# A change to a kernel

A Trainium2 kernel in Tile. Each change is traced through the code before it is run; then its result is given, and at the end why.

## The inputs

From the reference program:

~~~python
D_MODEL = 1024
BATCH = 1
SEQ = 512
DEPTH = 2
N_BRANCH = 4
MIX_W = D_MODEL // N_BRANCH
HEAD_DIM = 64
CONV_A_K = 31
NA_HEADS = MIX_W // HEAD_DIM
NA_ROWS = 8
NA_COLS = 16
GRID_W = 64
DIL_HEADS = MIX_W // HEAD_DIM
DIL_PAIRS = ((128, 1), (512, 4), (2048, 16))
SWA_Q_HEADS = MIX_W // HEAD_DIM
SWA_KV_HEADS = SWA_Q_HEADS // 2
SWA_WINDOW = 128
Q_BLOCK = 128
ROPE_THETA = 500000.0
ROPE_DIMS = HEAD_DIM // 4
D_FF = 2816
FFN_CONV_K = 3
EPS = 1e-6
NEG_INF = -1e30
IN_SIZES = (
    N_BRANCH * D_MODEL,
    2 * MIX_W,
    3 * NA_HEADS * HEAD_DIM,
    3 * DIL_HEADS * HEAD_DIM,
    SWA_Q_HEADS * HEAD_DIM,
    2 * SWA_KV_HEADS * HEAD_DIM,
)
N_IN = sum(IN_SIZES)
IN_SPLITS = [int(s) for s in np.cumsum(IN_SIZES)[:-1]]
kernel_name = 'hybrid_gated_parallel_encoder'
_drawn_inputs = setup_inputs
def setup_inputs(seed: int = 0) -> dict:
    key = jax.random.key(seed)
    ks = jax.random.split(key, 24)
    f32 = jnp.float32
    def nrm(k, shape, scale):
        return jax.random.normal(k, shape, f32) * scale
    def gain(k, shape):
        return 1.0 + 0.02 * jax.random.normal(k, shape, f32)
    return {
        'x': nrm(ks[0], (BATCH, SEQ, D_MODEL), 1.0),
        'g_mix': gain(ks[1], (DEPTH, D_MODEL)),
        'w_in': nrm(ks[2], (DEPTH, D_MODEL, N_IN), D_MODEL ** -0.5),
        'gate_b': nrm(ks[3], (DEPTH, N_BRANCH, D_MODEL), 0.01),
        'a_conv_w': nrm(ks[4], (DEPTH, CONV_A_K, MIX_W), CONV_A_K ** -0.5),
        'a_conv_b': nrm(ks[5], (DEPTH, MIX_W), 0.01),
        'a_ln_g': gain(ks[6], (DEPTH, MIX_W)),
        'a_ln_b': nrm(ks[7], (DEPTH, MIX_W), 0.01),
        'na_qn': gain(ks[8], (DEPTH, HEAD_DIM)),
        'na_kn': gain(ks[9], (DEPTH, HEAD_DIM)),
        'na_rpb': nrm(ks[10], (DEPTH, NA_HEADS, 2 * NA_ROWS - 1, 2 * NA_COLS - 1), 0.1),
        'dil_qn': gain(ks[11], (DEPTH, HEAD_DIM)),
        'dil_kn': gain(ks[12], (DEPTH, HEAD_DIM)),
        'swa_qn': gain(ks[13], (DEPTH, HEAD_DIM)),
        'swa_kn': gain(ks[14], (DEPTH, HEAD_DIM)),
        'swa_sink': nrm(ks[15], (DEPTH, SWA_Q_HEADS), 1.0),
        'w_branch': nrm(ks[16], (DEPTH, N_BRANCH, MIX_W, D_MODEL), MIX_W ** -0.5),
        'w_out': nrm(ks[17], (DEPTH, D_MODEL, D_MODEL), D_MODEL ** -0.5),
        'g_ffn': gain(ks[18], (DEPTH, D_MODEL)),
        'w_up': nrm(ks[19], (DEPTH, D_MODEL, 2 * D_FF), D_MODEL ** -0.5),
        'ffn_conv_w': nrm(ks[20], (DEPTH, FFN_CONV_K, 2 * D_FF), FFN_CONV_K ** -0.5),
        'ffn_conv_b': nrm(ks[21], (DEPTH, 2 * D_FF), 0.01),
        'w_down': nrm(ks[22], (DEPTH, D_FF, D_MODEL), D_FF ** -0.5),
    }
def setup_inputs(seed=0):
    import zlib
    import numpy as np
    out = dict(_drawn_inputs(seed))
    spreads = {}
    factors = {'g_mix': 4.214,
     'gate_b': 8.0,
     'a_conv_b': 5.786,
     'a_ln_g': 4.534,
     'a_ln_b': 8.0,
     'na_qn': 8.0,
     'na_kn': 8.0,
     'na_rpb': 5.194,
     'dil_qn': 8.0,
     'dil_kn': 8.0,
     'swa_qn': 8.0,
     'swa_kn': 8.0,
     'swa_sink': 8.0,
     'g_ffn': 2.801,
     'ffn_conv_b': 5.59}
    for name, (base, spread) in spreads.items():
        noise = np.random.default_rng([zlib.crc32(name.encode()), seed]).standard_normal(out[name].shape)
        drawn = base * np.exp(spread * noise) if base else spread * noise
        out[name] = __import__('jax').numpy.asarray(drawn.astype(out[name].dtype))
    for name, factor in factors.items():
        out[name] = (out[name] * factor).astype(out[name].dtype)
    return out
~~~

## The kernel

This version passes the check below. Parts that the changes do not touch are left out, as marked.

~~~python
from contextlib import ExitStack
from itertools import chain
import numpy as np
import concourse.bass as bass
from concourse import mybir
F32 = mybir.dt.float32
F32R = mybir.dt.float32r
I32 = mybir.dt.int32
AF = mybir.ActivationFunctionType
ALU = mybir.AluOpType
AX = mybir.AxisListType
PSUM = bass.MemoryType.PSUM
P = 128
L = 2
D = 1024
S = 512
KT = D // P
NB = S // P
DFF = 2816
# ... lines 20 to 26 stand in the diff
    for i, g in enumerate(SEVEN):
        for n, at in (('A11', 0), ('S3', 4), ('A22', 6), ('S2', 8), ('A12', 9), ('S1', 10), ('S4', 12)):
            slots[7 * i + at] = ('seven', g, n)
    steps = [w for g in range(SEVEN[0]) for w in whole(g)]
    after = [w for g in range(SEVEN[-1] + 1, NP2) for w in whole(g)]
# ... lines 32 to 38 stand in the diff
MIX = (0, 1, 4, 5, 2, 3, 6, 7)
EARLY = (15, 16, 17, 18, 19, 20)
EPS = 1e-6
BIG = 1e30
EB = 4
LAG = 3
FIRST = 4000
_PAR = {}
_npar = 0
for _n, _w in (('g_mix', 8), ('g_ffn', 8), ('gate_b', 32), ('a_conv_w', 62), ('a_conv_b', 2), ('ln_g', 2),
# ... lines 49 to 52 left out
C_ID, C_ONE, C_COS, C_SIN, C_DIL, C_SWA = 0, 128, 136, 200, 264, 1160
NCST = 1544
NRES = C_DIL
WARM = 18
PHASE = 24
PHASES = [tuple(range(j, min(j + 2, NP2))) for j in range(0, NP2, 2)]
ORDER = (1, 2, 3, 0)
COL_A, COL_NA, COL_DIL, COL_SWA = 4096, 4608, 5376, 6144
def weight_units():
# ... lines 62 to 69 left out
    for n in ORDER[:3]:
        for d in range(8):
            units.append(('in_d', n * D + d * P, 1024))
# ... lines 73 to 78 left out
    for g in range(NP2):
        if g in SEVEN:
# ... lines 81 to 89 left out
def pack_weights(w_in, w_branch, w_out, w_up, w_down):
    out = np.empty((L, WLEN), np.float32)
    for l in range(L):
        off = 0
        for kind, a, n in UNITS:
# ... lines 95 to 103 left out
            elif kind == 'quarter':
                g, r, c = a
                if g in ('ga', 'gb'):
                    src = w_in[l][:, ORDER[3] * D:(ORDER[3] + 1) * D].reshape(4, 2, P, 2, 2, 2, P)
# ... lines 108 to 175 left out
class Trunk:
# ... lines 177 to 180 left out
    def weights(self, upto, ahead=3000, parts=1, queue=None):
        nc = self.nc
        while self.w_emitted < min(upto, len(self.w_list)):
# ... lines 184 to 189 left out
            with self.tc.high_priority(offset=ahead):
                self.w_fast = (self.w_fast + 1) % 4 if n == 0 else 0
                if n == 0 and self.w_fast in (3, 0):
                    raw = self.fp.tile([P, 1024], F32, name="w_raw", tag="w_more", bufs=2)
                else:
                    raw = self.wpool.tile([P, 1024], F32, name="w_raw", tag="w_raw", bufs=2)
                hi = self.wpool.tile([P, 1024], F32R, name="w_hi", tag="w_hi", bufs=3)
                lo = self.wpool.tile([P, 1024], F32R, name="w_lo", tag="w_lo", bufs=3)
                src = pieces()
                n = sum(p.shape[1] for p in src)
                if len(src) == 1:
                    cut = [slice(i * n // parts, (i + 1) * n // parts) for i in range(parts)]
# ... lines 202 to 206 left out
                for i in range(parts):
                    s = slice(i * n // parts, (i + 1) * n // parts)
                    w = nc.scalar.activation(hi[:, s], raw[:, s], AF.Copy)
                    self.first_hi = self.first_hi or w
                    nc.vector.tensor_tensor(lo[:, s], raw[:, s], hi[:, s].bitcast(F32), ALU.subtract)
            self.w_ready.append((hi, lo))
# ... lines 213 to 217 left out
    def mm(self):
        return self.psum.tile([P, 512], F32, name="mm", tag="mm", bufs=4)
    def aux(self):
        return self.psum.tile([P, 512], F32, name="aux", tag="aux", bufs=4)
    def prod(self, ps, wh, wl, xh, xl, start, stop):
        mm = self.nc.tensor.matmul
        mm(ps, lhsT=wh, rhs=xh, start=start, stop=False)
        mm(ps, lhsT=wh, rhs=xl, start=False, stop=False)
        self.last_mm = mm(ps, lhsT=wl, rhs=xh, start=False, stop=stop)
# ... lines 227 to 233 left out
        return self.tc.high_priority(offset=FIRST)
    def block(self, ps):
        hi, lo = self.unit()
        for k in range(KT):
            s = slice(k * P, (k + 1) * P)
            self.prod(ps, hi[:, s], lo[:, s], self.Xh[k], self.Xl[k], k == 0, k == KT - 1)
            if k == KT // 2 - 1:
                self.tick()
    def rsqrt(self, pool, x, shape, y):
        self.newton(x, pool.tile(shape, I32, name="rs_i", tag="rs_i", bufs=2),
                    pool.tile(shape, F32, name="rs_q", tag="rs_q", bufs=2), y)
    def newton(self, x, ii, q, y):
        v = self.nc.vector
        v.tensor_single_scalar(ii, x.bitcast(I32), 1, ALU.logical_shift_right)
        v.tensor_scalar(y.bitcast(I32), ii, -1.0, float(0x5f3759df), ALU.mult, ALU.add)
        for _ in range(3):
            v.scalar_tensor_tensor(q, y, -0.5, y, ALU.mult, ALU.mult)
            v.tensor_tensor(q, q, x, ALU.mult)
            v.scalar_tensor_tensor(y, q, 1.5, y, ALU.add, ALU.mult)
    def par(self, name, i, rows=slice(None)):
        c = _PAR[name] + i
        return self.prm[rows, c:c + 1]
    def start_norm(self, g):
        self.gains = lambda d: self.par(g, d)
        self.sqacc = self.norm.tile([P, S + PHASE], F32, name="sqacc", tag="RB", bufs=1)[:, :S]
        self.Xh, self.Xl = [], []
    def norm_tile(self, d, xn, pool, lead=False):
        nc = self.nc
        g = self.gains(d)
        xh = self.xpool.tile([P, S], F32R, name=f"xh{d}", tag=f"xh{d}", bufs=1)
        xl = self.xpool.tile([P, S], F32R, name=f"xl{d}", tag=f"xl{d}", bufs=1)
        if lead:
            nc.vector.tensor_scalar(xh[:, :256], xn[:, :256], g, None, ALU.mult)
            nc.scalar.activation(xh[:, 256:], xn[:, 256:], AF.Copy, scale=g)
        else:
            nc.scalar.activation(xh, xn, AF.Copy, scale=g)
        nc.vector.scalar_tensor_tensor(xl, xn, g, xh.bitcast(F32), ALU.mult, ALU.subtract)
        self.Xh.append(xh)
        self.Xl.append(xl)
        if d == 0:
            with self.tc.issue_after(self.first_hi.ins):
                nc.scalar.activation(self.sqacc, xn, AF.Square)
        else:
            sq = pool.tile([P, S], F32, name="sq", tag=self.sq_tag, bufs=2)
            nc.scalar.activation(sq, xn, AF.Square)
            nc.vector.tensor_tensor(self.sqacc, self.sqacc, sq, ALU.add)
    def broadcast_norm(self):
        nc = self.nc
# ... lines 282 to 302 stand in the diff
        nc = self.nc
        sqacc = self.sqacc
        self.rstd = self.norm.tile([P, NB], F32, name="rstd", tag="rstd", bufs=2)
        rstd = self.rstd
        def work():
            for _ in range(delay):
                yield
            ps = self.mm()
            for b in range(NB):
                nc.tensor.matmul(ps[:, b:b + 1], lhsT=sqacc[:, b * P:(b + 1) * P],
                                 rhs=self.cst[:, C_ONE:C_ONE + 1], start=True, stop=True)
            with self.first():
                v = self.norm.tile([P, NB], F32, name="ms", tag="ms", bufs=2)
                nc.vector.tensor_scalar(v, ps[:, 0:NB], 1.0 / D, EPS, ALU.mult, ALU.add)
                self.rsqrt(self.norm, v, [P, NB], rstd)
            row = self.dram.tile([S], F32, name="row", tag="row", bufs=2)
            nc.gpsimd.dma_start(row.rearrange("(p b) -> p b", p=P), rstd)
            for _ in range(mid):
                yield
            raw = self.scratch()
            nc.gpsimd.dma_start(raw, row.unsqueeze(0).broadcast_to([P, S]))
            for _ in range(later):
                yield
            self.RB = self.norm.tile([P, S + PHASE], F32, name="RB", tag="RB", bufs=1)[:, :S]
            nc.scalar.activation(self.RB.rearrange("q (b p) -> q b p", b=NB),
                                 raw.rearrange("q (p b) -> q b p", b=NB), AF.Copy)
            yield
        self.side.append(work())
    def glu(self):
        nc = self.nc
        for j in range(2):
# ... lines 334 to 336 left out
            ps = self.mm()
            self.block(ps)
            t = self.gp.tile([P, S], F32, name="t1", tag="t1", bufs=2)
            nc.vector.tensor_tensor(t, ps, self.RB, ALU.mult)
            th = self.gp.tile([P, S], F32, name="th", tag="th", bufs=3)
            nc.scalar.activation(th, t, AF.Tanh, scale=0.5)
            self.tick()
            ps = self.mm()
            self.block(ps)
            a = self.gp.tile([P, S], F32, name="t1", tag="t1", bufs=2)
            nc.vector.scalar_tensor_tensor(a, ps, 0.5, self.RB, ALU.mult, ALU.mult)
# ... lines 348 to 350 left out
    def conv(self):
# ... lines 352 to 354 left out
        for j in range(2):
            u = self.glu_u[j]
            acc = self.gp.tile([P, 542], F32, name="cv", tag="cv", bufs=4)[:, :S]
            w = lambda t: self.par('a_conv_w', j * 31 + t)
            v.tensor_scalar(acc, u[:, 0:S], w(0), self.par('a_conv_b', j), ALU.mult, ALU.add)
            for t in range(1, 31):
                self.after_mm(v.scalar_tensor_tensor(acc, u[:, t:t + S], w(t), acc, ALU.mult, ALU.add))
                if t % 5 != 2:
                    yield
            accs.append(acc)
        while not self.closing:
            yield
        mv = self.norm.tile([P, NB, 2], F32, name="mv", tag="mv", bufs=1)
        st = self.norm.tile([P, NB, 6], F32, name="bst", tag="bst", bufs=1)
        pss = []
        for h in range(2):
            ps = self.mm()
            for b in range(2):
                for j in range(2):
                    tb = 2 * h + b
                    nc.tensor.transpose(out=ps[:, (b * 2 + j) * P:(b * 2 + j + 1) * P],
                                        in_=accs[j][:, tb * P:(tb + 1) * P], identity=self.ident)
# ... lines 377 to 379 left out
            pss.append(ps)
        ve = self.norm.tile([P, NB], F32, name="ms", tag="ms", bufs=2)
        v.tensor_scalar(ve, mv[:, :, 1], 1.0, EPS, ALU.mult, ALU.add)
        r = self.norm.tile([P, NB], F32, name="rln", tag="rln", bufs=1)
        self.rsqrt(self.norm, ve, [P, NB], r)
        yield
# ... lines 386 to 413 left out
    def token_major(self, evac, banks=None):
        pss = [(banks or self.mm)() for _ in range(NB)]
        mm = self.nc.tensor.matmul
# ... lines 417 to 421 left out
        for k in range(KT - 2):
            if k % 2 == 0:
                hi, lo = self.unit()
# ... lines 425 to 427 left out
        hi, lo = self.unit()
# ... lines 429 to 437 left out
    def qk_stats(self, Q, nq, nk, rope):
# ... lines 439 to 441 left out
        ss = self.ap.tile([P, NB, 16], F32, name="ss", tag="ss", bufs=2)[:, :, :8]
# ... lines 443 to 468 left out
    def qk_norm(self, Q, nq, nk, gcol):
# ... lines 470 to 473 left out
        halves = (slice(0, 64), slice(64, 128))
# ... lines 475 to 487 left out
        steps = [[] for _ in range(4)]
# ... lines 489 to 539 left out
    def project_v(self, Vn, Vd):
        vn = self.ap.tile([P, 2, 2, 4, P], F32R, name="pt", tag="pt", bufs=2)
        turn = self.dram.tile([S // 8, 8, 4 * P], F32, name="turn", tag="turn", bufs=1)
# ... lines 543 to 580 left out
    def beside(self, g):
        done = []
        def work():
            yield from g
            done.append(True)
# ... lines 586 to 590 left out
    def attention(self, kind, V, yi):
# ... lines 592 to 654 left out
        def values(h, hf):
# ... lines 656 to 661 left out
            for n, (kb, qs) in enumerate(kbs):
# ... lines 663 to 674 left out
            with self.first():
                nc.scalar.activation(tmp, po[64:128, :256], AF.Copy)
                v.tensor_tensor(rows, two(po[0:64, :256]), two(tmp), ALU.add)
                v.tensor_tensor(rows, two(po[0:64, 256:]), rows, ALU.add)
            if h % 2 == 1 and hf == 1:
# ... lines 680 to 684 left out
                nc.scalar.activation(oh, s_, AF.Copy)
                v.tensor_tensor(ol, s_, oh.bitcast(F32), ALU.subtract)
        items = [(h, i) for h in range(4) for i in pairs[0] + pairs[1]]
        es, n = {}, len(items)
        for t in range(n + LAG + 2):
# ... lines 690 to 698 left out
            yield 'free' if t == n - 2 else None
    def gates(self, n, blocks=range(8)):
# ... lines 701 to 705 left out
        for d in blocks:
            ps = self.mm()
            self.block(ps)
            t1 = self.gp.tile([P, S], F32, name="t1", tag="t1", bufs=2)
            v.tensor_tensor(t1, ps, self.RB, ALU.mult)
            th = self.gp.tile([P, S], F32, name="th", tag="th", bufs=3)
            nc.scalar.activation(th, t1, AF.Tanh, scale=0.5, bias=self.gbh[:, n * 8 + d:n * 8 + d + 1])
# ... lines 713 to 721 left out
    def gate_forms(self):
# ... lines 723 to 725 left out
        def work():
            xs = []
            def load(j):
                x = self.op.tile([P, 1024], F32, name="xf", tag=f"mh{j}", bufs=1)
                for e in range(2):
                    self.paced(nc.gpsimd.dma_start(x[:, e * S:(e + 1) * S], self.xres[2 * j + e]))
                xs.append(x)
            load(0)
            yield
            for j in range(4):
                x = xs[j]
                if j < 3:
                    load(j + 1)
                for e in range(2):
                    s = slice(e * S, (e + 1) * S)
                    nc.scalar.activation(x[:, s], x[:, s], AF.Copy, scale=self.par('g_mix', 2 * j + e))
                yield
                b11, b12, b21, b22 = (x[:, n * 256:(n + 1) * 256] for n in range(4))
                t = self.op.tile([P, 1024], F32, name="forms", tag=f"ml{j % 2}", bufs=1)
                t1, t2, t3, t4 = (t[:, n * 256:(n + 1) * 256] for n in range(4))
                v.tensor_tensor(t3, b12, b22, ALU.subtract)
# ... lines 747 to 753 stand in the diff
                yield
        self.side.append(work())
    def gate_x(self, n, j):
        form = {'S1': 0, 'S2': 1, 'S3': 2, 'A22': 3}.get(n)
        if form is not None:
            return [t[:, form * 256:(form + 1) * 256] for t in self.gforms[j]]
        k, h = {'A11': (0, 0), 'A12': (1, 0), 'S4': (1, 1)}[n]
        return [t[2 * j + k][:, h * 256:(h + 1) * 256] for t in (self.Xh, self.Xl)]
    def gate_unit(self, g, n):
        b = g, {'S3': 'B', 'A22': 'B', 'A12': 'C'}.get(n, 'A')
        start = n in ('S3', 'A11', 'A12')
        if start:
            self.banks[b] = self.mm() if n == 'A12' else self.aux()
        ps = self.banks[b]
        hi, lo = self.unit()
        for e in range(2):
            o = ps[:, e * 256:(e + 1) * 256]
            for j in range(4):
                s = slice((2 * j + e) * P, (2 * j + e + 1) * P)
                xh, xl = self.gate_x(n, j)
                for i, (w, x) in enumerate(((hi, xh), (hi, xl), (lo, xh))):
# ... lines 775 to 778 left out
    def gate_done(self, g, n, ps):
        nc = self.nc
        v = nc.vector
        if n in ('A11', 'S3', 'S2'):
            tag, bufs = ("th", 3) if n == 'S2' else ("t1", 2) if n == 'A11' else ("xn", 2)
            t = self.svs[g, n] = (self.op if n == 'S3' else self.gp).tile([P, S], F32, name="sv", tag=tag, bufs=bufs)
            with self.first():
                nc.scalar.activation(t, ps, AF.Copy)
        if n == 'S2':
            r, h = 1, 0
            v.tensor_tensor(t, self.banks[g, 'B'], t, ALU.subtract)
# ... lines 790 to 792 left out
        elif n == 'S1':
            r, h, t = 1, 1, self.svs[g, 'S3']
            with self.first():
                v.tensor_tensor(t, t, ps, ALU.subtract)
# ... lines 797 to 801 left out
        cols = slice(h * 256, (h + 1) * 256)
        half = self.RB[:, cols].unsqueeze(1).broadcast_to([P, 2, 256])
        v.tensor_tensor(two(t), two(ps if n == 'S4' else t), half, ALU.mult)
        for e in range(2):
# ... lines 806 to 812 left out
            nc.scalar.activation(self.ths[d][:, cols], t[:, e * 256:(e + 1) * 256], AF.Tanh, scale=0.5,
                                 bias=self.gbh[:, c:c + 1])
    def last_gate(self):
        self.banks, self.svs, self.ths = {}, {}, [None] * 8
        self.MH = [None] * 8
        for i, (g, n) in enumerate(GATE_STEPS):
            self.gate_unit(g, n)
            if i in (11, 13):
                bu = self.unit()
                for q, d in enumerate(MIX[:4] if i == 11 else MIX[4:]):
                    self.branch(ORDER[3], d, bu, self.ths[d], q)
    def branch(self, n, d, bu, th, q=None):
        nc = self.nc
        v = nc.vector
        while self.Y[n] is None:
            self.tick()
        yh, yl = self.Y[n]
        q = d % 4 if q is None else q
        ps = self.mm()
        for k in range(2):
            s = slice((q * 2 + k) * P, (q * 2 + k + 1) * P)
# ... lines 834 to 840 left out
        t = self.gp.tile([P, S], F32, name="t1", tag="t1", bufs=2)
        v.scalar_tensor_tensor(t, th, 1.0, ps, ALU.add, ALU.mult)
        (v if n == ORDER[3] or n == ORDER[2] and d >= 4 else nc.gpsimd).tensor_tensor(m, m, t, ALU.add)
        if n == ORDER[3]:
# ... lines 845 to 847 left out
            nc.scalar.activation(mh, m, AF.Copy, scale=0.5)
            v.scalar_tensor_tensor(ml, m, 0.5, mh.bitcast(F32), ALU.mult, ALU.subtract)
            self.MH[d] = mh, ml
    def tick(self):
        for g in list(self.side):
            with self.tc.issue_after(self.last_mm.ins):
                r = next(g, 'end')
            if r == 'end':
                self.side.remove(g)
            if r in ('end', 'free') and g is self.head:
                self.head = None
                self.activate()
        self.served += self.pace
        while self.slow and self.served >= 0:
            us = next(self.slow[0], None)
            if us is None:
# ... lines 864 to 866 left out
        return bool(self.side)
    def activate(self):
        if self.head is None and self.waiting:
            self.head = self.waiting.pop(0)
            self.side.append(self.head)
# ... lines 872 to 874 left out
    def finish(self, g):
        while g in self.side or g in self.waiting:
            self.tick()
    def load_res(self, d, pool, tag="xr"):
        xr = pool.tile([P, S], F32, name="xr", tag=tag, bufs=2 if tag == "xr" else 1)
        self.nc.sync.dma_start(xr, self.xres[d])
        return xr
    def update(self, d, ps, pool, xr=None):
        nc = self.nc
        xr = xr or self.load_res(d, pool)
        xn = pool.tile([P, S], F32, name="xn", tag="xn", bufs=2)
# ... lines 886 to 923 stand in the diff
            return [t[:, form * 256:(form + 1) * 256] for t in self.forms[j]]
        k, h = {'A11': (0, 0), 'A12': (1, 0), 'S4': (1, 1)}[n]
        return [t[2 * j + k][:, h * 256:(h + 1) * 256] for t in (self.Xh, self.Xl)]
    def seven(self, g, n):
        nc = self.nc
        v = nc.vector
# ... lines 930 to 932 left out
        if start:
            st[bank] = self.mm() if bank == 'C' else self.aux()
        ps = st[bank]
        hi, lo = self.unit()
        for e in range(2):
            o = ps[:, e * 256:(e + 1) * 256]
            for j in range(4):
                s = slice((2 * j + e) * P, (2 * j + e + 1) * P)
                xh, xl = self.seven_x(n, j)
                for i, (w, x) in enumerate(((hi, xh), (hi, xl), (lo, xh))):
# ... lines 943 to 948 left out
        half = lambda h: self.RB[:, h * 256:(h + 1) * 256].unsqueeze(1).broadcast_to([P, 2, 256])
        place = lambda r, h: self.U[1 - r][:, :, 1 + h * 256:257 + h * 256]
        tags = {'A11': 0, 'S3': 2, 'S2': 4}
        if n in tags:
            st[n] = self.fp.tile([P, S], F32, name="sv", tag=f"e{tags[n] + g % 2}", bufs=1)
            with self.first():
                nc.scalar.activation(st[n], ps, AF.Copy)
        if n == 'S2':
            t = st['S2']
            v.tensor_tensor(t, st['B'], t, ALU.subtract)
# ... lines 959 to 962 left out
            v.tensor_tensor(place(0, 0), two(t), half(0), ALU.mult)
        elif n == 'S1':
            t = st['S3']
            with self.first():
                v.tensor_tensor(t, t, ps, ALU.subtract)
            v.tensor_tensor(place(1, 1), two(t), half(1), ALU.mult)
# ... lines 969 to 974 stand in the diff
    def conv_part(self, i, s):
        nc = self.nc
        v = nc.vector
        c = i + s * NF
        u = self.U[s][:, i % 2]
        y = self.fp.tile([P, S], F32, name=f"cy{s}", tag=f"cy{s}", bufs=2)
        w = lambda t: self.par('ffn_conv_w', c * 3 + t)
        nc.scalar.activation(y, u[:, 1:513], AF.Identity, scale=w(1), bias=self.par('ffn_conv_b', c))
        v.scalar_tensor_tensor(y, u[:, 0:512], w(0), y, ALU.mult, ALU.add)
        v.scalar_tensor_tensor(y, u[:, 2:514], w(2), y, ALU.mult, ALU.add)
        if s == 0:
            si = self.fp.tile([P, S], F32, name="fth", tag="fth", bufs=2)
# ... lines 987 to 991 left out
        if i % 2 == 0:
            self.fpair = self.fp.tile([P, 1024], F32, name="f", tag=f"fp{i // 2}", bufs=1)
# ... lines 994 to 998 left out
    def ffn(self, l, last):
        nc = self.nc
        v = nc.vector
        self.U = []
        for i in range(2):
            u = self.conv_tile(f"U{i}")
            nc.gpsimd.memset(u[:, :, 0:1], 0.0)
# ... lines 1006 to 1012 stand in the diff
            if kind == 'seven':
                self.seven(a, b)
                continue
            if kind == 'free':
                ps = held.pop((a, b))
            else:
                ps = self.mm()
                self.block(ps)
                self.tick()
            if kind == 'held':
                held[a, b] = ps
            else:
                v.tensor_tensor(self.U[b][:, a % 2, 1:513], ps, self.RB, ALU.mult)
# ... lines 1026 to 1031 left out
    def turn_res(self, d):
        nc = self.nc
        xr = self.fp.tile([P, S], F32, name="xr", tag="xr", bufs=2)
        nc.sync.dma_start(xr, self.xres[d])
        xn = self.fp.tile([P, S], F32, name="xn", tag="xn", bufs=2)
        nc.vector.transpose(xn, xr)
        rows = self.resT.rearrange("(i a) c -> a i c", a=32)
        for q in range(4):
            nc.sync.dma_start(rows[:, :, d * P + 32 * q:d * P + 32 * q + 32],
                              xn[32 * q:32 * q + 32].rearrange("a (i b) -> a i b", b=32))
# ... lines 1042 to 1055 left out
    def seven_unit(self, l, g, n):
        nc = self.nc
        q = lambda r, c: self.quarters[l][g, r - 1, c - 1]
        if n[0] == 'A':
            if n == 'A11':
                pool, tag = (self.op, "chain") if g in ('ga', 'gb') else (self.fp, "w_more")
                raw = pool.tile([P, 1024], F32, name="chain", tag=tag, bufs=2)
            else:
                raw = self.wpool.tile([P, 1024], F32, name="w_raw", tag="w_raw", bufs=2)
            nc.sync.dma_start(raw, q(int(n[1]), int(n[2])))
            self.raws[g, n] = raw
        else:
            raw = self.raws[g, 'A22' if n == 'S1' else 'A11']
        hi = self.wpool.tile([P, 1024], F32R, name="w_hi", tag="w_hi", bufs=3)
        lo = self.wpool.tile([P, 1024], F32R, name="w_lo", tag="w_lo", bufs=3)
        nc.scalar.activation(hi, raw, AF.Copy)
        nc.vector.tensor_tensor(lo, raw, hi.bitcast(F32), ALU.subtract)
# ... lines 1073 to 1075 left out
        return hi, lo
    def weight_sums(self, l):
        add = lambda *a, **k: self.paced(self.nc.gpsimd.dma_start(*a, **k))
# ... lines 1079 to 1087 left out
        b11, b12, b21, b22 = range(4)
        for d, s in ((s3, b12), (s1, b11)):
            for part, t, src in items:
                add(part(t, d), part(src, s))
                yield 9
        for d, s in ((s3, b11), (s1, b21)):
            for part, t, src in items:
                add(part(t, d), part(src, s), accum_op=ALU.add)
                yield 9
        for d, b, s in ((s2, s3, b21), (s4, s2, b22)):
            for part, t, src in items:
                add(part(t, d), part(t, b))
                yield 9
            for part, t, src in items:
                add(part(t, d), part(src, s), accum_op=ALU.add)
                yield 9
    def pair_tags(self, j):
        x = [f"x{n}{d}" for d in range(KT) for n in 'hl']
        late = [(f"lt{n // 2}", n % 2) for n in range(10)]
        hi = [f"fh{2 * j}", f"fh{2 * j + 1}"] if j < len(EARLY) else x[2 * (j - len(EARLY)):][:2]
        lo = ["lo", "lo"] if j == 0 else [(f"fp{j - 1}", 0), (f"fp{j - 1}", 1)]
        a = (["e0", "e1"], ["e2", "e3"], ["e4", "e5"], late[0:2], late[2:4], late[4:6],
             ["xr", "xr"], ["xn", "xn"], ["cy0", "cy0"], ["cy1", "cy1"], x[10:12])[j]
        s4 = (late[6:8], late[8:10], ["e6", "e7"], x[12:14], x[14:16], ["t3", "t2"])[j // 2]
        return hi + lo + a + s4
    def conv_tile(self, tag):
        shape = [P, 2, 514 + 56 * (tag == 'U1')] if tag[0] == 'U' else [P, S]
        return self.fp.tile(shape, F32, name=tag, tag=tag, bufs=1 if tag[0] == 'U' else 2)
    def split_pair(self, F, j, got):
        nc = self.nc
        v = nc.vector
        fi, fk = F[2 * j:2 * j + 2]
        def tile(t):
# ... lines 1121 to 1129 stand in the diff
        if j % 2 == 0:
            got['b'] = [tile(t) for t in tags[6:]]
        lo, hi = slice(0, 256), slice(256, 512)
        bh, bl = (t[:, (lo, hi)[j % 2]] for t in got['b'])
        a = self.fp.tile([P, S], F32, name="sum", tag="xr" if j < len(EARLY) else "fth", bufs=2)
        def split(h, l, x):
            nc.scalar.activation(h, x, AF.Copy)
            v.tensor_tensor(l, x, h.bitcast(F32), ALU.subtract)
        v.tensor_tensor(a[:, lo], fi[:, hi], fk[:, hi], ALU.subtract)
        v.tensor_tensor(fi[:, hi], fi[:, lo], fi[:, hi], ALU.subtract)
        v.tensor_tensor(a[:, hi], a[:, lo], fi[:, lo], ALU.subtract)
# ... lines 1141 to 1143 left out
        v.tensor_tensor(fk[:, lo], fk[:, lo], a[:, hi], ALU.add)
        split(bh, bl, fk[:, lo])
# ... lines 1146 to 1148 left out
    def down(self, F, last):
        nc = self.nc
        v = nc.vector
        mm = nc.tensor.matmul
        def prod(ps, x, w, c, start, stop, again=False):
            cols = slice(c * S, (c + 1) * S)
            mm(ps, lhsT=x[0], rhs=w[0][:, cols], start=start, stop=False, skip_group_check=again)
            mm(ps, lhsT=x[0], rhs=w[1][:, cols], start=False, stop=False, skip_group_check=again)
            self.last_mm = mm(ps, lhsT=x[1], rhs=w[0][:, cols], start=False, stop=stop, skip_group_check=again)
        got, todo = self.got, list(range(len(EARLY), NP2))
        A, B = ([self.mm() for _ in range(2)] for _ in range(2))
        E, C = ([self.aux() for _ in range(2)] for _ in range(2))
# ... lines 1161 to 1169 left out
        xt = {(b, 0): us[b // 2][:, b % 2, :S] for b in range(NB)}
        xt.update({(b, 1): self.conv_tile(f"cy{b % 2}") for b in range(NB)})
        if last:
            for b, h in ((2, 0), (3, 0), (0, 0), (1, 0), (2, 1), (3, 1), (0, 1), (1, 1)):
                nc.sync.dma_start(xt[b, h], self.resT[b * P:(b + 1) * P, h * S:(h + 1) * S])
            u = [self.fp.tile([P, S], F32, name="xn", tag="xn", bufs=2) for _ in range(2)]
        else:
            u = [xt[2, 1], xt[3, 1]]
            xr = [self.load_res(d, self.fp, f"e{d}" if d < 6 else "xr") for d in range(KT)]
        def add(t, x):
            v.tensor_tensor(t, t, x, ALU.add)
        for b in range(2):
            nc.scalar.activation(u[b], A[b], AF.Copy)
        for b in range(2):
            add(u[b], B[b])
        def less(t, x):
            v.tensor_tensor(t, t, x, ALU.subtract)
        for b in range(2):
# ... lines 1188 to 1191 left out
            else:
                v.tensor_tensor(t, u[b], C[b], ALU.add)
                v.tensor_tensor(t, E[b], t, ALU.subtract)
# ... lines 1195 to 1200 left out
        for banks, x, n, h in ((A, 'a12', 0, 1), (E, 'a22', 0, 0), (C, 's4', 2, 1)):
            whole = len(PHASES) - 2 * (banks is C)
            for js in PHASES[:whole]:
                w = self.unit()
                for e, j in enumerate(js):
                    for b in range(2):
                        prod(banks[b], got[j][x][b], w, e, False, j == NP2 - 1, True)
                if banks is C and not last and js[0] < 4:
                    for d in js:
                        self.update(d, self.turn_back(xt, d), self.fp, xr[d])
            ws = [(js, self.unit()) for js in PHASES[whole:]]
            for b in range(2):
                for js, w in ws:
                    for e, j in enumerate(js):
                        prod(banks[b], got[j][x][b], w, e, False, j == NP2 - 1, True)
                t = xt[n + b, h]
                if last or banks is C:
                    with self.first():
                        add(t, banks[b])
                elif banks is E:
                    v.tensor_tensor(t, banks[b], u[b], ALU.subtract)
                else:
                    nc.scalar.activation(t, banks[b], AF.Copy)
                if last:
                    self.store(xt, n + b, h)
        def rest():
            for d in range(4, KT):
                self.update(d, self.turn_back(xt, d), self.fp, xr[d])
                if d % 2 == 1:
                    yield
        if not last:
            self.side.append(rest())
    def turn_back(self, xt, d):
        ps = self.mm()
        for b in range(NB):
            self.nc.tensor.transpose(out=ps[:, b * P:(b + 1) * P],
                                     in_=xt[b, d // 4][:, d % 4 * P:(d % 4 + 1) * P], identity=self.ident)
# ... lines 1238 to 1240 left out
    def run(self):
        nc, tc = self.nc, self.tc
        with ExitStack() as st:
            pool = lambda name, **k: st.enter_context(tc.tile_pool(name=name, bufs=1, **k))
            self.const = pool("const")
            self.xpool = pool("xparts")
            self.wpool = pool("weights")
            self.norm = pool("norm")
            self.psum = pool("psum", space=PSUM)
# ... lines 1250 to 1256 stand in the diff
                    src = self.W[l, off:off + n * P].rearrange("(p c) -> p c", p=P)
                    off += n * P
                    if kind == 'quad':
                        quads.append(src)
                    elif kind == 'quarter':
                        quarters[a] = src
                    elif kind == 'up':
# ... lines 1264 to 1266 left out
                    else:
                        if kind == 'out' and a == 0:
                            for i, (g, s) in enumerate(GATE_STEPS):
# ... lines 1270 to 1273 left out
                for kind, a, b in UP_STEPS:
                    if kind == 'seven':
                        self.w_list.append((kind, (l, a, b)))
                    elif kind != 'free':
# ... lines 1278 to 1286 left out
            self.side, self.slow, self.waiting, self.head = [], [], [], None
            self.pace = self.served = 0.0
            self.cst = self.const.tile([P, NRES], F32, name="cst", tag="cst", bufs=1)
            self.ident = self.cst[:, C_ID:C_ID + P]
            self.prm = self.const.tile([P, NPAR], F32, name="prm", tag="prm", bufs=1)
            warm = self.const.tile([P, 1], F32, name="warm", tag="warm", bufs=1)
            with tc.tile_pool(name="first", bufs=1, reuse_waits="tile") as first:
# ... lines 1294 to 1296 left out
                ps = self.aux()
# ... lines 1298 to 1303 left out
                for d in range(KT):
                    if d == 0:
                        xn = x0[:, KT:]
                        for s in (slice(0, KT + 256), slice(KT + 256, KT + S)):
                            nc.sync.dma_start(x0[:, s], self.X0[:, s])
                    else:
                        xn = first.tile([P, S], F32, name="xn", tag="xn", bufs=7)
                        nc.sync.dma_start(xn, self.xT[d - 1])
# ... lines 1312 to 1314 left out
                    self.norm_tile(d, xn, first, d == 0)
                    if d in (1, 3):
                        self.weights(2 + d // 2, 0)
                    if d == 2:
                        nc.sync.dma_start(self.prm, self.PAR[0])
                nc.sync.dma_start(self.cst, self.CST[:, :NRES])
                self.finish_norm(7, 10)
# ... lines 1322 to 1327 stand in the diff
    def layer(self, l):
        tc = self.tc
        last = l == L - 1
        self.Y, self.mixed, self.MH, self.glu_u = [None] * 4, [], [], []
        with tc.tile_pool(name="gate", bufs=1, reuse_waits="tile") as self.gp:
            with tc.tile_pool(name="attn", bufs=1, reuse_waits="tile") as self.ap:
                self.scratch = lambda: self.gp.tile([P, S], F32, name="raw", tag="t1", bufs=2)
                pss = self.token_major(None, self.aux) if l == 0 else self.early
                Q = self.new_Q()
                for b in range(NB):
                    self.evac_q(Q)(b, pss[b])
# ... lines 1339 to 1355 left out
                self.side.append(self.conv())
                V = self.new_V()
                Q = self.project_swa(V)
                ready = self.beside(self.qk_stats(Q, 4, 2, 2))
                swa = chain(ready, self.qk_norm(Q, 4, 2, 4), self.attention('swa', V, 3))
                self.queue(swa)
                self.pace = 3.6
                for n in ORDER[:2]:
# ... lines 1364 to 1369 stand in the diff
                self.gates(ORDER[2], range(4, 8))
                self.finish(forms)
                self.closing = True
                self.last_gate()
# ... lines 1374 to 1382 stand in the diff
                                ws.append(self.unit())
                            hi, lo = ws[e]
                            for i in range(k0, k1):
                                k = MIX[i]
                                s = slice(k * P, (k + 1) * P)
# ... lines 1388 to 1394 stand in the diff
            self.resT = self.dram.tile([S, D], F32, name="resT", tag="resT", bufs=1)
        with tc.tile_pool(name="ffn", bufs=1, reuse_waits="tile") as self.fp:
            self.scratch = lambda: self.fp.tile([P, S], F32, name="raw", tag="cy0", bufs=2)
# ... lines 1398 to 1403 stand in the diff
            self.sq_tag = "fth"
            self.start_norm('g_mix')
# ... lines 1406 to 1411 stand in the diff
        nc = self.nc
        gb = self.const.tile([P, 32], F32, name="gbh", tag="gbh", bufs=2)
        o = _PAR['gate_b']
        nc.vector.tensor_scalar(gb, self.prm[:, o:o + 32], 0.5, None, ALU.mult)
        self.gbh = gb
        o = _PAR['qkg']
# ... lines 1418 to 1424 left out
        for t in range(4):
            g = self.prm[:, o + 16 * t:o + 16 * t + 16].unsqueeze(1).broadcast_to([P, NB, 16])
            for c0, lst, nm in ((C_COS, self.rope_c, 'rc'), (C_SIN, self.rope_s, 'rs')):
                r = self.const.tile([P, NB, 16], F32, name=f"{nm}{t}", tag=f"{nm}{t}", bufs=1)
                nc.vector.tensor_tensor(r, self.cst[:, c0:c0 + 64].rearrange("p (b e) -> p b e", b=NB), g, ALU.mult)
                lst.append(r)
def kernel(**inputs):
# ... lines 1432 to 1445 left out
    out = nc.dram_tensor("out", (S, D), F32, kind="ExternalOutput").ap()
# ... lines 1447 to 1449 left out
    return np.asarray(r.results[0]["out"]).reshape(1, S, D)
~~~

## The check

Each version is built for the chip and then run in the instruction-level simulator with its race detector on. The run must end, and the outputs must be finite and agree with the reference within bounds. A version can fail by a data race, a semaphore race, a deadlock, NaN or inf, wrong values, a read of memory that it has not written, or a refusal by the build. The simulator fills memory that was never written with NaN and refuses most reads of bytes that still belong to an earlier tile. Tile gives a tile its slot at its first write; tiles of one tag take their slots in the order in which the code first writes them, while other ready work may be reordered; a deadlock over slots is found when the kernel is built.

## Change 1, to the kernel above

~~~diff
--- before.py
+++ after.py
@@ -20,7 +20,7 @@
 NF = DFF // P
 NP2 = NF // 2
 CHUNK = 4
-SEVEN = (2, 3, 4, 5, 6, 7)
+SEVEN = (1, 2, 3, 4, 5, 6, 7)
 def up_steps():
     whole = lambda g: [('whole', 2 * g + i, s) for i in range(2) for s in range(2)]
     slots = {}
@@ -32,7 +32,11 @@
     own = [slots[t] for t in sorted(slots)]
     late = [('held',) + w[1:] for w in after[:2]]
     own = own[:-4] + late[:1] + own[-4:-1] + late[1:] + own[-1:]
-    return steps[:-2] + own[:1] + steps[-2:] + own[1:] + [('free',) + w[1:] for w in after[:2]] + after[2:]
+    turn = lambda w, ss: [(w,) + s[1:] for s in ss]
+    steps = turn('held', steps[:2]) + steps[2:]
+    head = steps[:-2] + own[:1] + steps[-2:]
+    head[3:3] = turn('free', steps[:2])
+    return head + own[1:] + turn('free', after[:2]) + after[2:]
 UP_STEPS = up_steps()
 GATE_STEPS = [('ga', 'A11'), ('ga', 'A12'), ('gb', 'A11'), ('gb', 'A12'), ('ga', 'S3'), ('ga', 'A22'), ('gb', 'S3'),
               ('gb', 'A22'), ('ga', 'S2'), ('ga', 'S1'), ('gb', 'S2'), ('gb', 'S1'), ('ga', 'S4'), ('gb', 'S4')]
@@ -282,21 +286,29 @@
         v = nc.vector
         sqacc = self.sqacc
         def work():
-            tile = lambda n, t, dt: self.fp.tile([P, S], dt, name=n, tag=t, bufs=1)
-            one, hi, lo = (tile(n, t, F32R) for n, t in (("one", "e0"), ("sqh", "e1"), ("sql", "e2")))
-            v.memset(one[:, :P].bitcast(F32), 1.0)
+            yield
+            one, dg = (self.fp.tile([P, S], F32, name=n, tag=t, bufs=1) for n, t in (("one", "e0"), ("dg", "e1")))
+            v.memset(one[:, :P], 1.0)
+            ps = self.aux()
+            for b in range(NB):
+                nc.tensor.matmul(ps[:, b:b + 1], lhsT=sqacc[:, b * P:(b + 1) * P],
+                                 rhs=self.cst[:, C_ONE:C_ONE + 1], start=True, stop=True)
             with self.first():
-                nc.scalar.activation(hi, sqacc, AF.Copy)
-                v.tensor_tensor(lo, sqacc, hi.bitcast(F32), ALU.subtract)
+                ms = self.norm.tile([P, NB], F32, name="ms", tag="ms", bufs=2)
+                v.tensor_scalar(ms, ps[:, 0:NB], 1.0 / D, EPS, ALU.mult, ALU.add)
+                r = self.norm.tile([P, NB], F32, name="rstd", tag="rstd", bufs=2)
+                self.rsqrt(self.norm, ms, [P, NB], r)
+                for b in range(NB):
+                    nc.scalar.activation(dg[:, b * P:(b + 1) * P], self.ident, AF.Copy, scale=r[:, b:b + 1])
+            yield
             yield
             ps = self.aux()
-            for x in (hi, lo):
-                nc.tensor.matmul(ps, lhsT=one[:, :P], rhs=x, start=x is hi, stop=x is lo)
-            ms, q = (tile(n, t, F32) for n, t in (("ms", "e3"), ("rs_q", "e5")))
+            for b in range(NB):
+                nc.tensor.matmul(ps[:, b * P:(b + 1) * P], lhsT=one[:, :P], rhs=dg[:, b * P:(b + 1) * P], start=True,
+                                 stop=True)
             self.RB = self.norm.tile([P, S + PHASE], F32, name="RB", tag="RB", bufs=1)[:, :S]
             with self.first():
-                v.tensor_scalar(ms, ps, 1.0 / D, EPS, ALU.mult, ALU.add)
-                self.newton(ms, tile("rs_i", "e4", I32), q, self.RB)
+                nc.scalar.activation(self.RB, ps, AF.Copy)
             yield
         self.side.append(work())
     def finish_norm(self, delay, later=0, mid=0):
@@ -747,7 +759,7 @@
                 v.tensor_tensor(t1, b11, b12, ALU.subtract)
                 v.tensor_tensor(t2, t3, b11, ALU.subtract)
                 v.tensor_tensor(t4, b21, t2, ALU.add)
-                hi, lo = (self.op.tile([P, 1024], F32R, name="form", tag=f"gf{2 * j + n}", bufs=1) for n in range(2))
+                hi, lo = (self.formp.tile([P, 1024], F32R, name="form", tag=f"gf{2 * j + n}", bufs=1) for n in range(2))
                 nc.scalar.activation(hi, t, AF.Copy)
                 v.tensor_tensor(lo, t, hi.bitcast(F32), ALU.subtract)
                 self.gforms.append((hi, lo))
@@ -886,38 +898,26 @@
         nc.vector.tensor_tensor(xn, ps, xr, ALU.add)
         nc.sync.dma_start(self.xnew[d], xn)
         self.norm_tile(d, xn, pool)
+        return xn
     def new_res(self):
         return [self.dram.tile([P, S], F32, name=f"res{d}", tag=f"res{d}", bufs=2) for d in range(KT)]
-    def seven_forms(self):
+    def ffn_form(self, j, xs):
         nc = self.nc
         v = nc.vector
-        self.forms = []
-        tags = [f"lt{n}" for n in range(5)] + ["fp8", "fp9", "fp10"]
-        xs = []
-        for j in range(4):
-            x = self.fp.tile([P, 1024], F32, name="xf", tag=f"fp{2 + j}", bufs=1)
-            for e in range(2):
-                nc.gpsimd.dma_start(x[:, e * S:(e + 1) * S], self.xres[2 * j + e])
-            xs.append(x)
-        def work():
-            for j, x in enumerate(xs):
-                for e in range(2):
-                    s = slice(e * S, (e + 1) * S)
-                    nc.scalar.activation(x[:, s], x[:, s], AF.Copy, scale=self.par('g_ffn', 2 * j + e))
-                yield
-                b11, b12, b21, b22 = (x[:, n * 256:(n + 1) * 256] for n in range(4))
-                t = self.fp.tile([P, 1024], F32, name="forms", tag=f"fp{6 + j % 2}", bufs=1)
-                t1, t2, t3, t4 = (t[:, n * 256:(n + 1) * 256] for n in range(4))
-                v.tensor_tensor(t3, b12, b22, ALU.subtract)
-                v.tensor_tensor(t1, b11, b12, ALU.subtract)
-                v.tensor_tensor(t2, t3, b11, ALU.subtract)
-                v.tensor_tensor(t4, b21, t2, ALU.add)
-                hi, lo = (self.fp.tile([P, 1024], F32R, name="form", tag=tags[2 * j + n], bufs=1) for n in range(2))
-                nc.scalar.activation(hi, t, AF.Copy)
-                v.tensor_tensor(lo, t, hi.bitcast(F32), ALU.subtract)
-                self.forms.append((hi, lo))
-                yield
-        self.side.append(work())
+        x = self.op.tile([P, 1024], F32, name="xg", tag="xg", bufs=1)
+        for e in range(2):
+            nc.scalar.activation(x[:, e * S:(e + 1) * S], xs[e], AF.Copy, scale=self.par('g_ffn', 2 * j + e))
+        b11, b12, b21, b22 = (x[:, n * 256:(n + 1) * 256] for n in range(4))
+        t = self.op.tile([P, 1024], F32, name="forms", tag="forms", bufs=1)
+        t1, t2, t3, t4 = (t[:, n * 256:(n + 1) * 256] for n in range(4))
+        v.tensor_tensor(t3, b12, b22, ALU.subtract)
+        v.tensor_tensor(t1, b11, b12, ALU.subtract)
+        v.tensor_tensor(t2, t3, b11, ALU.subtract)
+        v.tensor_tensor(t4, b21, t2, ALU.add)
+        hi, lo = (self.formp.tile([P, 1024], F32R, name="form", tag=f"gf{2 * j + n}", bufs=1) for n in range(2))
+        nc.scalar.activation(hi, t, AF.Copy)
+        v.tensor_tensor(lo, t, hi.bitcast(F32), ALU.subtract)
+        self.forms.append((hi, lo))
     def seven_x(self, n, j):
         form = {'S1': 0, 'S2': 1, 'S3': 2, 'A22': 3}.get(n)
         if form is not None:
@@ -969,6 +969,8 @@
             for i in range(2):
                 self.conv_part(2 * g + i, 0)
         elif n == 'S4':
+            if g == SEVEN[-1]:
+                self.fp2 = self.right("late")
             v.tensor_tensor(place(0, 1), two(ps), half(1), ALU.mult)
             for i in range(2):
                 self.conv_part(2 * g + i, 1)
@@ -1006,7 +1008,6 @@
             nc.gpsimd.memset(u[:, :, 513:514], 0.0)
             self.U.append(u)
         self.F, self.got, self.silus, self.sevens, self.last = [], {}, {}, {}, last
-        self.seven_forms()
         held = {}
         self.pace = 0.0
         for kind, a, b in UP_STEPS:
@@ -1121,9 +1122,10 @@
             if isinstance(t, tuple):
                 t, n = t
                 if n == 0:
-                    self.halves[t] = self.fp.tile([P, 1024], F32R, name=f"p{t}", tag=t, bufs=1)
+                    pool = self.fp2 if t[:2] == "lt" else self.fp
+                    self.halves[t] = pool.tile([P, 1024], F32R, name=f"p{t}", tag=t, bufs=1)
                 return self.halves[t][:, n * S:(n + 1) * S]
-            pool = self.xpool if t[:2] in ("xh", "xl") else self.fp
+            pool = self.xpool if t[:2] in ("xh", "xl") else self.fp2 if t[:2] in ("fh", "t2", "t3") else self.fp
             return pool.tile([P, S], F32R, name=f"p{t}", tag=t, bufs=2 if t in ("lo", "xr", "xn", "cy0", "cy1") else 1)
         tags = self.pair_tags(j)
         ih, kh, il, kl, ah, al = (tile(t) for t in tags[:6])
@@ -1250,7 +1252,7 @@
             self.dram = pool("dram", space=bass.MemoryType.DRAM)
             self.w_list = []
             self.quads, self.sums, self.all_quads, self.quarters = [], [], [], []
-            self.halves, self.raws = {}, {}
+            self.halves, self.raws, self.side_pool = {}, {}, None
             for l in range(L):
                 off, quads, quarters, ups, mixing = 0, [], {}, {}, []
                 for kind, a, n in UNITS:
@@ -1322,6 +1324,13 @@
             self.xres = [self.X0[:, KT:]] + [self.xT[d] for d in range(KT - 1)]
             for l in range(L):
                 self.layer(l)
+    def right(self, name=None):
+        if self.side_pool:
+            self.side_pool.__exit__(None, None, None)
+            self.side_pool = None
+        if name:
+            self.side_pool = self.tc.tile_pool(name=name, bufs=1, side="right", reuse_waits="tile")
+            return self.side_pool.__enter__()
     def load_prm(self, l):
         self.prm = self.const.tile([P, NPAR], F32, name="prm", tag="prm", bufs=1)
         self.nc.sync.dma_start(self.prm, self.PAR[l])
@@ -1364,6 +1373,7 @@
                     self.gates(n)
                 self.gates(ORDER[2], range(4))
                 self.finish(swa)
+            self.formp = self.right("forms")
             with tc.tile_pool(name="outp", bufs=1, reuse_waits="tile") as self.op:
                 self.gate_forms()
                 forms = self.side[-1]
@@ -1374,9 +1384,10 @@
                 self.pace = 0.0
                 self.xnew = self.new_res()
                 self.start_norm('g_ffn')
+                self.forms = []
                 for d in range(0, KT, 2):
                     cuts = (0, KT - 2, KT) if d == 0 else (0, KT)
-                    pss, ws = [self.mm(), self.mm()], []
+                    pss, ws, new = [self.mm(), self.mm()], [], []
                     for k0, k1 in zip(cuts, cuts[1:]):
                         for e in range(2):
                             if k0 == 0:
@@ -1388,7 +1399,8 @@
                                 self.prod(pss[e], hi[:, s], lo[:, s], self.MH[k][0], self.MH[k][1], i == 0,
                                           i == KT - 1)
                             if k1 == KT:
-                                self.update(d + e, pss[e], self.op)
+                                new.append(self.update(d + e, pss[e], self.op))
+                    self.ffn_form(d // 2, new)
                 self.xres = self.xnew
                 self.broadcast_norm()
         if last:
@@ -1398,6 +1410,7 @@
             F = self.ffn(l, last)
             if last:
                 self.down(F, True)
+                self.right()
                 return
             self.load_prm(l + 1)
             self.xnew = self.new_res()
@@ -1406,6 +1419,7 @@
             self.down(F, False)
             self.finish_norm(5, 8, 4)
             self.early = self.token_major(None, self.aux)
+            self.right()
             self.xres = self.xnew
             self.sq_tag = "sq"
     def derive_params(self):
~~~

### Trace

1. The diff, hunk by hunk.
- `SEVEN` gains group 1. `up_steps` turns the first two whole steps into `held`/`free`.
- `broadcast_norm` now gets statistics from four one-column matmuls, then a diagonal `dg` and four broadcast matmuls. It uses tags `e0`, `e1`, `ms`, `rstd`, `rs_i`, `rs_q`, `RB`, and two `aux` banks.
- `gate_forms` puts its `gf0..7` tiles in `self.formp`.
- `update` returns `xn`. `seven_forms` is replaced by `ffn_form`, with `op` tags `xg` and `forms` and outputs in `formp` under `gf0..7`.
- `seven` opens `fp2` at S4 of the last group. `ffn` drops `seven_forms()`. `split_pair` takes `lt*`, `fh*`, `t2`, `t3` from `fp2`.
- `right` opens and closes one right-hand pool. `layer` opens `forms`, sets `self.forms`, calls `ffn_form` per pair, and closes the right pool at the ends.

2. `up_steps` by hand. NP2 = 11. The offsets 0, 4, 6, 8, 9, 10, 12 are 0, 4, 6, 1, 2, 3, 5 modulo 7, so 49 slots for seven groups do not collide. `steps` is whole(0): (0,0), (0,1), (1,0), (1,1), and the first two become `held`. `steps[:-2]` is held 00, held 01. `head` becomes held 00, held 01, A11 of g1, whole 10, whole 11. Inserting at 3 gives held 00, held 01, A11, free 00, free 01, whole 10, whole 11. `own[-1]` is S4 of g7 at slot 54. `held.pop((a, b))` finds (0,0), (0,1), later (16,0), (16,1). Each key is popped after it is set.

3. Is RB ready when free 00 reads it? Each held step ticks at `k == KT // 2 - 1` and again after the block, so two held steps give four ticks. The generator runs as follows: tick 1 reaches the first bare `yield`; tick 2 does statistics, rsqrt and `dg`; tick 3 passes the second bare `yield`; tick 4 writes RB and sets `self.RB`. Free 00 follows, and A11 in `seven` only copies its bank. The count is enough. With `steps` left as whole, the first multiplication would have come after two ticks and read the stale RB, which explains the new turn.

4. RB and `sqacc` share tag `RB` with bufs 1. The last readers of `sqacc` are the tick 2 matmuls, traced before the tick 4 write of RB. The slot frees in that order, with no cycle: `dg` depends on ps, and RB depends on `dg`.

5. Values of the new norm. `lhsT=sqacc[:, b*P:(b+1)*P]` with the ones column gives ps[p, b] as the sum for token b*128+p. `dg` block b is the identity scaled by `r[:, b]` per partition. Ones transposed times that gives r of token b*128+n in column n on every partition. RB[:, b*128+n] is right.
Each column group is a complete start/stop matmul. The Trainium skill's PSUM page says a first matmul clears the bits of the bank but not the data, so the four single-matmul groups keep one another's results. ACT reads `ident` from SBUF with a [P,1] scale, which is legal. `one[:, :P]` is memset before use, and all 512 columns of `dg` are written before they are read.

6. Tags `e0`, `e1`: can A11 of g1 take `e1` (0 + 1 % 2) over a live `dg`? `dg` is last read by the tick 4 matmuls, emitted before `seven(1,'A11')`, and the slot passes by tile release. `e0` next goes to g2's A11. This closes. `rs_i` and `rs_q` are in norm at [P,NB], as in `finish_norm`.

7. PSUM. Two `mm` banks are held for 00 and 01 while A11 uses `aux`; two `mm` banks remain. Free 00 and 01 come before the next whole steps. `aux` serves the two norm banks in turn, each released by a DVE or ACT read. At the tail two `mm` are held, one of them beside the C bank, as the unchanged tail orders them. No slot cycle.

8. Weights. A11 of g1 now sits third among the ffn units, and it takes `w_more` from `self.fp`. Could lookahead emit it before `fp` opens? `unit()` is left out. What can be read is that `w_hi` has three buffers, and that `w_fast` counts only units with `n == 0`: from a start of 0 it counts 1, 2 for the first two such units and reaches `w_more` of `self.fp` only at the third. In the old order the third unit also reached `self.fp`, if the left-out `n` is 0 for these units. So the third position appears to be emitted only after `fp` opens. This is not proved by a printed line. Afterwards whole 10 and whole 11 come while A11 holds one `w_more` slot, before g2's A11. That is the old pattern one group earlier.

9. `UP_STEPS` feeds `w_list`: `held` is appended and `free` is not, matching `self.unit()` being called in held and whole but not in free. The packing of quarters follows `if g in SEVEN`. The bodies are left out, but the branch depends on the same constant.

10. `ffn_form`. `new` holds two `xn` tiles with bufs 2, both read by ACT before the next pair is written. `xg` is fully written from two halves of 512. `t1..t4` cover all 1024 columns of `forms`: t3, t1, t2, t4. `b11 = x[:, 0:256]` and so on are the same blocks as before. `self.par('g_ffn', ...)` uses layer l's `prm`, since `load_prm(l + 1)` comes after `ffn`. `self.forms` gets j = 0..3 in order before any `seven_x`.
The `gf` slots are reused from the gate forms, whose last readers are in `last_gate`, traced earlier. No deadlock.

11. `xres` is no longer reread through `gpsimd.dma_start`, so those waits go with the removed loads. The tags `fp2..fp10` and `lt*` lose their form users and keep the feed-forward ones.

12. Pool lifetimes. `forms` opens on the right before `outp` and stays through `ffn`. At S4 of g7, `right("late")` closes it. S1 of g7 (slot 52) is the last user of forms, and S4 reads `Xh`, `Xl` only. Is `fp2` needed earlier? `EARLY` starts at 15, and group 7 ends with index 15, whose `conv_part(15, 1)` follows the opening in the same branch. The call line is left out, but the number fits the opening of `fp2`. `fp2` stays open through `down`, then `right()` clears it. Layer 1 reopens `forms` with `side_pool` None.

13. Space in `ffn`: lt 5 x 4 KiB, fh 12 x 2 KiB, t2 and t3 4 KiB make 48 KiB moved from `fp` to the right. The forms take 32 KiB there at an earlier time, so the peak does not grow. In `outp`, the `gf` 32 KiB move from `op` to the right, and `xg` and `forms` add 8 KiB. The total of that phase cannot be formed because the gate tiles are left out. This stays an open risk, as does the `side="right"` argument.

14. U tiles: free 00, 01, whole 10, 11 write U before S2 of g1 at slot 8, so the old order of groups holds and `F` is appended by ascending index.

15. Weighing. No printed line reads stale or unwritten bytes, and no cycle was found. The riskiest access is free 00 reading RB, closed by the four ticks of two held blocks against the four steps of `work`. The remaining risk is space in `outp`, 8 KiB larger, and the left-out lookahead. The forecast is a pass, with a build refusal as the next likeliest outcome.

Verdict before the run: it passes the check (chance of passing: 77 in 100).

### Result

The version passed the check. It also gave the right result on a Trainium2 chip.

## Why change 1 passed

A near version deadlocked:

~~~text
DeadlockException: Deadlock detected!
Tile prm_7252 (needed by I-7253, InstDMACopy from kernel.py::1332) is waiting for a slot of tag 'prm' (without tag= or offset=, a tile's tag is its name) of pool 'const' (bufs=1); all of that tag's slots are held by prm_73.
Tile sqacc_4381 (needed by I-4447, InstActivation from kernel.py::275) is waiting for a slot of tag 'RB' of pool 'norm' (bufs=1); all of that tag's slots are held by RB_663.
Tile sq_4561 (needed by I-4562, InstActivation from kernel.py::278) is waiting for a slot of tag 'sq' (without tag= or offset=, a tile's tag is its name) of pool 'outp' (bufs=2); all of that tag's slots are held by sq_4463, sq_4519.
[cut]
~~~

From that version to this one:

~~~diff
--- before.py
+++ after.py
@@ -33,5 +33,9 @@
     late = [('held',) + w[1:] for w in after[:2]]
     own = own[:-4] + late[:1] + own[-4:-1] + late[1:] + own[-1:]
-    return steps[:-2] + own[:1] + steps[-2:] + own[1:] + [('free',) + w[1:] for w in after[:2]] + after[2:]
+    turn = lambda w, ss: [(w,) + s[1:] for s in ss]
+    steps = turn('held', steps[:2]) + steps[2:]
+    head = steps[:-2] + own[:1] + steps[-2:]
+    head[3:3] = turn('free', steps[:2])
+    return head + own[1:] + turn('free', after[:2]) + after[2:]
 UP_STEPS = up_steps()
 GATE_STEPS = [('ga', 'A11'), ('ga', 'A12'), ('gb', 'A11'), ('gb', 'A12'), ('ga', 'S3'), ('ga', 'A22'), ('gb', 'S3'),
~~~

Group 0's first product is the fragile place. `sqacc` and `RB` share tag `RB` of `norm` with `bufs=1`. The previous `RB` tile must therefore have its last reader before anything that depends on the new `sqacc`.

`work` sets the new `self.RB` only on its fourth `tick`: bare yield, statistics and `dg`, bare yield, broadcast. A whole step gives two ticks and then reads `self.RB`. Held 00 and 01 give four ticks with no such read, so `free` 00 takes the new tile. `head[3:3] = turn('free', steps[:2])` puts that read after both held blocks.

In the near version whole 00 multiplies after two ticks, while `self.RB` is still the old tile. The message matches: `sqacc_4381` waits for tag `RB`, held by `RB_663`. The likely cycle is this: the product needs a finished block, hence all of `Xh`. The first `xn` tile keeps its slot until the `Square` into `sqacc` has read it. The other `xn` slot (`bufs=2`) passes on up to `d` = 3, whose `Square` waits for an `sq` slot (`sq_4561`), because `sq_4463` and `sq_4519` wait to be added to `sqacc`. Both `xn` slots are then held, and the later `Xh` are not made. The `Square` into `sqacc` needs `RB_663` freed, and `RB_663` waits for the product. So the `sq` wait is likely a link of the cycle, and the `prm` wait a consequence.

The deciding rule comes from the code and the message: a one-slot tag passes on only after its holder's last access. The near version gave no program, so nothing reached a chip.

The trace in hindsight. The forecast was right. Step 3 decided it: two held blocks give four ticks, and `self.RB` is set on the fourth. It also saw that whole 00 would read the stale `RB`, but not that this ends as a slot deadlock. Step 4 tested only `sqacc` handing its slot to the new `RB`, never the old `RB` handing it to `sqacc`.

The first clause of step 11 is too wide: `gate_forms` still reads `self.xres` through `nc.gpsimd.dma_start`, and only the reread in `seven_forms` is gone.

Step 8 rested on left-out lines and a guessed starting count, step 9 on left-out packing, and step 12 on a left-out call. The pass settles for this kernel the open doubts of step 13, space in `outp` and `side="right"`, and shows the weight lookahead builds.

To carry over. When a change moves the first reader of a result that a stepped generator produces, count the ticks before that reader. If the result's tag has one slot shared with its own input, a read one step early keeps the old tile alive and can close a slot cycle.
